# Hybrid block: differential and stick-breaking attention, gated, merged, projected, normalised

A Trainium2 kernel in Tile, and a series of changes to it. Each change is traced through the code, then its result is given.

The kernel normalises 512 tokens and 16 meta rows, transposes them on the PE and keeps them as the F32R high and low parts `hTh` and `hTl`. It then walks through 16 units, eight differential heads ("d") and eight pairs of stick-breaking heads ("s"). In each unit `run(proj, steps)` adds up the times that the projection generators yield and issues each score, transpose, value or store step once the sum reaches that step's time, or after the last yield if it does not get there, so these numbers fix the order in which the code issues its instructions. Gated results, those of the last head and pair apart, wait in the DRAM tiles of `kept` until the last unit loads them; the final phase then merges both branches, applies the output projection, adds the residual and normalises. Tiles of one tag share `bufs` slots, and the framework orders accesses to a tile by the order in which the code issues them.

## The inputs

The reference program's inputs, by name, type and shape:

~~~text
x: float32 [1, 512, 1024]
meta_tokens: float32 [16, 1024]
emb_ln_g: float32 [1024]
emb_ln_b: float32 [1024]
w_in: float32 [1, 1024, 10240]
b_gate: float32 [1, 2, 1024]
diff_lambda: float32 [1, 4, 64]
diff_subln_g: float32 [1, 128]
w_br_diff: float32 [1, 1024, 1024]
w_br_sb: float32 [1, 1024, 1024]
w_out: float32 [1, 1024, 1024]
ln_g: float32 [1, 1024]
ln_b: float32 [1, 1024]
~~~

## The kernel

This version passes the check below. Parts that the changes do not touch are left out, as marked.

~~~python
from contextlib import ExitStack
import concourse.bass as bass
import concourse.tile as tile
from concourse import mybir
from concourse.bass import ds, ts
from concourse.masks import make_identity
from concourse._compat import with_exitstack
F32 = mybir.dt.float32
F32R = mybir.dt.float32r
BF16 = mybir.dt.bfloat16
AF = mybir.ActivationFunctionType
ALU = mybir.AluOpType
PSUM = bass.MemoryType.PSUM
P = 128
D = 1024
KT = D // P
S = 512
M = 16
L = M + S
NB = S // P
H2 = L // 2
EPS = 1e-5
LAM_INIT = 0.8 - 0.6
DN_ALPHA = 2.0 ** 0.25
NKEY = [M + P * (i + 1) for i in range(NB)]
AOFF = [0, 256, 640, 1152]
AW = 1792
ZOFF = [0, 144, 416, 816]
ZW = 1344
COL = dict(qd=0, kd=1024, vd=2048, gd=3072, qs=4096, ks=5120, vs=6144, gs=7168, md=8192, ms=9216)
ORDERED = [mybir.EngineType.PE, mybir.EngineType.DVE, mybir.EngineType.Activation, mybir.EngineType.Pool]
WARM = 14
SEVEN = 8
TD = (0.85, 11.0, 14.5)
QOFF = [0, 96, 224, 352, 480]
LO, HI = slice(0, 64), slice(64, 128)
@with_exitstack
def hybrid_block_kernel(ctx: ExitStack, tc: tile.TileContext, x, meta, emb_g, emb_b, w_in, b_gate,
# ... lines 39 to 45 left out
    const = ctx.enter_context(tc.tile_pool(name="const", bufs=1))
    hpool = ctx.enter_context(tc.tile_pool(name="hT", bufs=1))
    wpool = ctx.enter_context(tc.tile_pool(name="w", bufs=3))
    ypool = ctx.enter_context(tc.tile_pool(name="y", bufs=1))
    gpool = ctx.enter_context(tc.tile_pool(name="g", bufs=6))
    dram = ctx.enter_context(tc.tile_pool(name="dram", bufs=1, space=bass.MemoryType.DRAM))
    early = ExitStack()
    apool = early.enter_context(tc.tile_pool(name="a", bufs=3))
    pj = ctx.enter_context(tc.tile_pool(name="pj", bufs=3, space=PSUM))
    psc = ctx.enter_context(tc.tile_pool(name="psc", bufs=2, space=PSUM))
    ptp = ctx.enter_context(tc.tile_pool(name="ptp", bufs=2, space=PSUM))
    pav = ctx.enter_context(tc.tile_pool(name="pav", bufs=1, space=PSUM))
    UNITS = [("d", h) for h in range(8)] + [("s", p) for p in range(8)]
    seq = [("qd", 0), ("qd", 1), ("kd", 0), ("vd", 0)]
    for u, (kind, n) in enumerate(UNITS):
        if u + 1 < len(UNITS):
            other, i = UNITS[u + 1]
            seq += [(x + other, i) for x in ("w" if u + 1 >= SEVEN else "kv")]
            if u + 2 < len(UNITS):
                seq.append(("q" + UNITS[u + 2][0], UNITS[u + 2][1]))
            if kind == "s":
                seq += [("gd", n), ("gs", n)]
    seq += [("gd", 7), ("md", 0), ("md", 1), ("md", 2), ("gs", 7)]
    seq += [("md", j) for j in range(3, 8)] + [("ms", 0), ("ms", 1)] + [("BD", p) for p in range(4)]
    seq += [("ms", j) for j in range(2, 7)] + [("BS", p) for p in range(3)] + [("ms", 7), ("BS", 3)]
    items, names, loads = [], [], []
    for n, (kind, i) in enumerate(seq):
        if kind in ("BD", "BS", "wd", "ws"):
            if kind[0] == "B":
# ... lines 75 to 96 left out
    WOUT = len(loads) - 2 * KT
    left = [0] * len(loads)
    for item in items:
        for l in item if isinstance(item, tuple) else [item]:
            if l is not None:
                left[l] += 1
    for l in range(WOUT, len(loads)):
        left[l] = 1
    raw0 = ypool.tile([P, 4, KT, P], F32, tag="ys", name="raw0")
    raws, second, split, sums, later = {}, {}, [], {}, []
    rings = {"raw": (6, []), "rawk": (5, []), "rawa": (4, [])}
    sum_loads, other_loads = [[l for l, x in enumerate(loads) if (x[2] == "rawk") == y] for y in (True, False)]
    state = {"h": 0, "n": 0, "ahead": 4}
    pools = {"raw": wpool}
    def first_load(n):
        kind, i = seq[n]
        nc.sync.dma_start(raw0[:, n], w_in[:, :, ds(COL[kind] + i * P, P)])
    def fetch(most=99):
        for order in (sum_loads, other_loads):
            while order and most:
                l = order[0]
                src, more, tag = loads[l]
                bufs, log = rings[tag]
                if len(log) >= bufs and left[log[-bufs]] or tag not in pools:
                    break
                raw = pools[tag].tile([P, 4, P], F32, tag=tag, name=tag, bufs=bufs)
                nc.sync.dma_start(raw if l < WOUT else raw.rearrange("p a b -> p (a b)"), src)
                if more is not None:
                    second[l] = [lambda raw=raw, x=x: g.dma_start(raw, x, accum_op=ALU.add) for x in more]
                    if tag == "rawa":
# ... lines 127 to 134 left out
    def added(l):
        if second.get(l):
            placed(second[l].pop(0), ORDERED[3:])
    def add(h):
# ... lines 139 to 141 left out
        if first is not None and loads[first][2] == "rawa":
            raw = lp.tile([P, 4, P], F32, tag="sum", name="sum", bufs=1)
# ... lines 144 to 148 left out
    def hi(h):
# ... lines 150 to 153 left out
        wh, wl = [wpool.tile([P, 4, P], F32R, tag=w, name=w, bufs=6) for w in ("wh", "wl")]
# ... lines 155 to 176 left out
    def follow(ins, other):
        tc.add_manual_dep(ins, other.name, mybir.DependencyInfo(mybir.DependencyClass.NoSync, mybir.DependencyReason.DATA),
                          reason="order")
    def behind(name, on=True):
        if on:
# ... lines 182 to 184 left out
            state[name] = ins
    def placed(work, engines=ORDERED):
        ins = nc.cur_bb.bb.instructions
        n = len(ins)
        work()
        for e in engines:
            new = next((i for i in ins[n:] if i.engine == e), None)
            old = next((ins[m] for m in range(n - 1, max(n - 400, 0), -1) if ins[m].engine == e), None)
            if new is not None and old is not None:
                follow(new, old)
# ... lines 195 to 202 left out
    sp = start.enter_context(tc.tile_pool(name="start", bufs=1))
    rp = start.enter_context(tc.tile_pool(name="startr", bufs=2))
    rows = sp.tile([16, P], F32, name="rows")
# ... lines 206 to 208 left out
    xts = [sp.tile([P, D], F32, name=f"xt{i}") for i in range(NB)]
    xns = [sp.tile([P, D], F32, name=f"xn{i}") for i in range(NB)]
    mt = sp.tile([P, D], F32, name="mt")[:M]
    small = sp.tile([P, 512], F32, name="small")
# ... lines 213 to 227 left out
    idents = const.tile([P, 192], F32, name="idents")
# ... lines 229 to 231 left out
    negone = const.tile([P, 1], F32, name="negone")
    g.memset(negone, -1.0)
    neghalf = const.tile([P, 1], F32, name="neghalf")
    g.memset(neghalf, -0.5)
    epsr = const.tile([P, 1], F32, name="epsr")
    g.memset(epsr, EPS)
    ones = sp.tile([P, P], F32, name="ones")
    g.memset(ones, 1.0 / P)
    onesm = const.tile([P, P], F32R, name="onesm")
    v.tensor_copy(onesm, ones)
    cols = const.tile([P, 33], F32, name="cols")
    g08 = const.tile([P, 1], F32, name="g08")
    nlam = const.tile([P, 1], F32, name="nlam")
    xmv = const.tile([P, NB, 2], F32, name="xmv")
    xrs = const.tile([P, NB], F32, name="xrs")
    hTh = hpool.tile([P, KT, 48 + L], F32R, tag="hTh", name="hTh")[:, :, 48:]
    hTl = hpool.tile([P, KT, 48 + L], F32R, tag="hTl", name="hTl")[:, :, 48:]
    def rstd_of(pool, var, rs, n):
        e = pool.tile([P, 1], F32, tag="lne", name="lne")
        g.tensor_tensor(e[:n], var, epsr[:n], op=ALU.add)
        g.tensor_tensor(rs, e[:n], neghalf[:n], op=ALU.pow)
    first = len(nc.cur_bb.bb.instructions)
    warm = pj.tile([P, 512], F32, tag="pj", name="warm")[:, :P]
    def fill(count):
        for n in range(count):
            pe.matmul(warm, ident, ident, start=True, stop=True)
    fill(WARM)
    av0 = pav.tile([P, 512], F32, tag="av", name="cp")
    pe.transpose(av0[:, :16], rows, ident[:16, :16])
    mmv = sp.tile([M, 2], F32, name="mmv")
    mrs = sp.tile([M, 1], F32, name="mrs")
    mn = sp.tile([M, D], F32, name="mn")
    stt, nmr = {}, {}
    def stats(i, c):
        if c == 0:
            stt[i] = rp.tile([P, 2, 6], F32, tag="lnst", name="lnst", bufs=5)
        xt, n = (xts[i], P) if i < NB else (mt, M)
        v.bn_stats(stt[i][:n, c, :], xt[:, ts(c, 512)])
    def rstd(i, shift=False):
# ... lines 271 to 273 left out
        if shift:
            nmr[i] = rp.tile([P, 1], F32, tag="nmr", name="nmr")
            g.tensor_tensor(nmr[i], mv[:, 0:1], negone, op=ALU.mult)
            g.tensor_tensor(nmr[i], nmr[i], rs, op=ALU.mult)
    def norm_s(i, o):
        s.activation(xns[i][:, o], xts[i][:, o], AF.Identity, scale=xrs[:, i:i + 1], bias=nmr[i])
    def norm_v(i, o):
        v.tensor_scalar(xns[i][:, o], xts[i][:, o], xmv[:, i, 0:1], xrs[:, i:i + 1], op0=ALU.subtract, op1=ALU.mult)
    def turn(i, tps, ks=range(KT)):
        for k in ks:
            pe.transpose(tps[k // 2][:, ts(2 * (k % 2) + i % 2, P)], xns[i][:, ts(k, P)], ident)
    A0 = [[apool.tile([P, S], F32R, tag=f"A{c}", name=f"A{c}") for c in range(2)] for n in range(2)]
    HEADS = ((0, LO, HI), (1, HI, LO))
    def q_hi(n):
        s.activation(A0[n][0], pss[n], AF.Copy, scale=0.125)
        s.activation(A0[n][1][LO], pss[n][HI], AF.Copy, scale=0.125)
    def q_lo(n):
        for c, own, _ in reversed(HEADS):
            v.scalar_tensor_tensor(A0[n][c][HI], pss[n][own], 0.125, A0[n][0][own].bitcast(F32), op0=ALU.mult,
                                   op1=ALU.subtract)
    def banks(*of):
        return [pool.tile([P, 512], F32, tag=tag, name="bank") for pool, tag in of]
    PJ, SC, TP, AV = (pj, "pj"), (psc, "sc"), (ptp, "tp"), (pav, "av")
# ... lines 297 to 299 left out
    def pair_of(name, dtype=F32, n=L):
        return ypool.tile([P, 2, n], dtype, tag="two", name=name, bufs=5)
    hP = [pair_of("hF") for k in range(4)]
    hF = [hP[k % 4][:, k // 4, :] for k in range(KT)]
    hM = const.tile([P, KT, M], F32, name="hM")
# ... lines 305 to 313 left out
    def query(n, o, w, k):
        pe.matmul(pss[n][:, ds(o, w)], raw0[:, n, k, :], hF[k][:, ds(M + o, w)], start=(k == 0), stop=(k == KT - 1))
    HALF = slice(M, M + 256), slice(M + 256, L)
    def high(half, k, copy):
        copy(hTh[:, k, HALF[half]], hF[k][:, HALF[half]])
    def low(half, k):
        o = HALF[half]
        v.tensor_tensor(hTl[:, k, o], hF[k][:, o], hTh[:, k, o].bitcast(F32), op=ALU.subtract)
    def norms(i):
        norm_v(i, X0)
        norm_v(i, X1)
    def stat(i):
        stats(i, 0)
        stats(i, 1)
        rstd(i, shift=(i == 0))
    def norm0():
        norm_v(0, X0)
        norm_s(0, X1)
        s.copy(cols[:, :16], av0[:, :16])
    def mnorm():
        v.tensor_scalar(mn, mt, mmv[:, 0:1], mrs, op0=ALU.subtract, op1=ALU.mult)
# ... lines 335 to 345 left out
    def low_meta():
        v.tensor_tensor(hTl[:, :, :M], hM, hTh[:, :, :M].bitcast(F32), op=ALU.subtract)
    def more_banks():
        tps[1] += banks(SC, SC, TP)
    lsum = sp.tile([P, 2], F32, name="lsum")
    lscr = sp.tile([P, 64], F32, name="lscr")
    lexp = sp.tile([P, 2], F32, name="lexp")
    def lam0():
        for c in range(2):
            v.tensor_tensor_reduce(lscr, lamb[:, 2 * c, :], lamb[:, 2 * c + 1, :], 1.0, 0.0, ALU.mult, ALU.add,
                                   lsum[:, c:c + 1])
    def lam1():
        s.activation(lexp, lsum, AF.Exp)
    def lam2():
        v.tensor_scalar(nlam, lexp[:, 1:2], lexp[:, 0:1], -LAM_INIT, op0=ALU.subtract, op1=ALU.add)
# ... lines 361 to 368 left out
    def order(text):
        for step in text.split():
            if step in words:
                words[step]()
            else:
                steps[step[0]](*map(int, step[1:]))
    order("""S0 norm0 t00 t01 t02 t03 S1 F2 a00 a01 a02 a03 a04 a05 d06 d07 x00 x01 x02 x03 N1 t10 t11 x04 x05 x06 x07 t12 t13
             a10 a11 a12 a13 a14 a15 a16 a17 S2 m0 m1 mr N2 S3 mnorm
# ... lines 377 to 384 left out
    def then():
        q_hi(1)
        q_lo(1)
# ... lines 388 to 390 left out
    def proj_tok(res, kind, i):
        n = take(kind, i)
        ps = pj.tile([P, 512], F32, tag="pj", name="ps")
        for k in range(KT):
            if k % 4 == 0:
                prep(n + k // 4 + state["ahead"])
            _, wh, wl = split[n + k // 4]
            pe.matmul(ps, wh[:, k % 4, :], hTh[:, k, M:], start=(k == 0), stop=False)
            pe.matmul(ps, wh[:, k % 4, :], hTl[:, k, M:], start=False, stop=False)
            pe.matmul(ps, wl[:, k % 4, :], hTh[:, k, M:], start=False, stop=(k == KT - 1))
            if k < KT - 1:
                yield 0.64
        res.append(ps)
    def proj_pos(res, kind, i):
        n = take(kind, i)
        for c in range(2):
            ps = pj.tile([P, 512], F32, tag="pj", name="ps")
            if n > 4:
                prep(n + c + state["ahead"])
            for k in range(KT):
                _, wh, wl = split[n + k // 4]
                for m, (a, b) in enumerate(((wh, hTh), (wh, hTl), (wl, hTh))):
                    pe.matmul(ps[:, :H2], a[:, k % 4, :], b[:, k, ts(c, H2)], start=(k == 0 and m == 0),
                              stop=(k == KT - 1 and m == 2))
                if k < KT - 1:
                    yield 0.33
            res.append(ps)
            if c == 0:
                yield 0.33
    def gate(n, j, y, store=None):
        res = []
        yield from proj_tok(res, "g" + n, j)
        sg = gpool.tile([P, S], F32, tag="sg", name="sg")
        s.activation(sg, res[0], AF.Sigmoid)
        v.tensor_tensor(sg, res[0], sg, op=ALU.mult)
        y = y()
        g.tensor_tensor(y, sg, y, op=ALU.mult)
        if store is not None:
            nc.sync.dma_start(store, y)
        yield 0.64
    sm = {}
    def merge_gate(c, j, t=None):
        res = []
        yield from proj_tok(res, "m" + "ds"[c], j)
        if t is None:
            t = gpool.tile([P, S], F32, tag="sg", name=f"sm{c}")
        s.activation(t, res[0], AF.Sigmoid, bias=cols[:, 16 + 8 * c + j:17 + 8 * c + j])
        sm[c, j] = t
        yield 0.64
    def run(proj, steps=()):
        steps, now = sorted(steps, key=lambda x: x[0]), 0.0
        for part in proj:
            for dt in part:
                now += dt
                while steps and steps[0][0] <= now:
                    steps.pop(0)[1]()
        for _, step in steps:
            step()
    with tc.tile_pool(name="att", bufs=1) as ap:
        apads = []
        for n in range(2):
            a = ap.tile([P, AW], F32, name=f"apad{n}")
            for i in range(NB):
                g.memset(a[:, AOFF[i] + NKEY[i]:(AOFF + [AW])[i + 1]], 0.0)
            apads.append(a)
        tails = {}
        v4d = ap.tile([P, P], F32R, name="v4d")
        v4s = ap.tile([P, 4, 64], F32R, name="v4s")
        for n in ("d", 0, 1):
            tails[n] = (v4d if n == "d" else v4s[:, 2 * n:2 * n + 2].rearrange("p c d -> p (c d)"),
                        ap.tile([P, 32], F32R, name=f"a4{n}"))
        for t in (v4d, v4s, *(tails[n][1] for n in tails)):
            g.memset(t.bitcast(F32), 0.0)
        E = [ap.tile([P, ZW], F32, name=f"e{c}") for c in range(2)]
        diag, staged = [], []
        K = [ap.tile([P, 2, L], F32R, name=f"k{c}") for c in range(2)]
        for c in range(2):
            g.memset(K[c][HI, 1, :].bitcast(F32), 0.0)
        def stage_q(unit, kind, n):
            res = []
            yield from proj_tok(res, "q" + kind, n)
            ps = res[0]
            A = [apool.tile([P, S], F32R, tag=f"A{c}", name=f"A{c}") for c in range(2)]
            low = gpool.tile([P, S], F32R, tag="sg", name="low")
            s.activation(A[0], ps, AF.Copy, scale=0.125)
            v.scalar_tensor_tensor(low, ps, 0.125, A[0].bitcast(F32), op0=ALU.mult, op1=ALU.subtract)
            for o, src in ((A[1][LO], A[0][HI]), (A[1][HI], low[HI]), (A[0][HI], low[LO])):
                nc.sync.dma_start(o.bitcast(F32), src.bitcast(F32))
            unit["A"] = A
            yield 0.64
        def stage_k(unit, kind, n, direct=False):
            pss = []
            proj = proj_pos(pss, "k" + kind, n)
            for m in range(2):
                while len(pss) == m:
                    yield next(proj, 0.33)
                o, ps = ts(m, H2), pss[m][:, :H2]
                if direct:
                    s.copy(K[0][LO, 0, o], ps[LO])
                    v.tensor_tensor(K[0][LO, 1, o], ps[LO], K[0][LO, 0, o].bitcast(F32), op=ALU.subtract)
                    s.copy(K[0][HI, 0, o], ps[LO])
                    s.copy(K[1][HI, 0, o], ps[HI])
                    v.tensor_tensor(K[1][LO, 1, o], ps[HI], K[1][HI, 0, o].bitcast(F32), op=ALU.subtract)
                    s.copy(K[1][LO, 0, o], ps[HI])
                    continue
                t = ap.tile([P, 2, H2], F32R, tag="ks", name="ks", bufs=2)
                s.copy(t[:, 0], ps)
                v.tensor_tensor(t[:, 1], ps, t[:, 0].bitcast(F32), op=ALU.subtract)
                staged.append((o, t))
        def store_k():
            for o, t in staged:
                for c, own, _ in HEADS:
                    nc.sync.dma_start(K[c][LO, :, o].bitcast(F32), t[own].bitcast(F32))
                    nc.sync.dma_start(K[c][HI, 0, o].bitcast(F32), t[own, 0].bitcast(F32))
            staged.clear()
        def stage_v(unit, kind, n):
            pss = []
            proj = proj_pos(pss, "v" + kind, n)
            vT = ap.tile([P, L], F32, tag="vT", name="vT")
            for m in range(2):
                while len(pss) == m:
                    yield next(proj, 0.33)
                s.copy(vT[:, ts(m, H2)], pss[m][:, :H2])
            unit["vT"] = vT
        def input_sums(k):
            g.tensor_copy(hP[k][:, :, :M], hM[:, k:k + 5:4])
            b11, b12, b21, b22 = [hP[k][:, m, ts(n, H2)] for m in range(2) for n in range(2)]
            v.tensor_tensor(b22, b12, b22, op=ALU.subtract)
            v.tensor_tensor(b12, b11, b12, op=ALU.subtract)
            v.tensor_tensor(b11, b22, b11, op=ALU.subtract)
            v.tensor_tensor(b21, b11, b21, op=ALU.add)
            h, l = tS[0][:, k:k + 5:4], pair_of("tl", F32R)
            s.copy(h, hP[k])
            v.tensor_tensor(l, hP[k], h.bitcast(F32), op=ALU.subtract)
            tL.append(l)
        def stage_kv(unit, kind, n):
            i = take("w" + kind, n, 7)
            x, z, y = [pj.tile([P, 512], F32, tag="pj", name="q")[:, :H2] for m in range(3)]
            if not kvt:
                kvt.append(pair_of("kvt"))
            u, z7 = kvt[0][:, 0, :H2], kvt[0][:, 0, H2:]
            vT = kvt[0][:, 1, :] if UNITS.index((kind, n)) % 2 == 0 else ap.tile([P, L], F32, tag="vT", name="vT")
            of = [(hTh, [hTl[:, k] for k in range(KT)], m, n) for m, n in ((0, 0), (4, 0), (4, 1))]
            of += [(tS[0], [tL[k % 4][:, k // 4] for k in range(KT)], m, n) for m, n in ((0, 1), (0, 0), (4, 1), (4, 0))]
            def product(q, bank, b, start=True):
                prep(i + q + state["ahead"])
                _, wh, wl = split[i + q]
                bh, bl, m, half = of[b]
                for k in range(4):
                    h, l = bh[:, m + k, ts(half, H2)], bl[m + k][:, ts(half, H2)]
                    for j, (a, b) in enumerate(((wh, h), (wh, l), (wl, h))):
                        pe.matmul(bank, a[:, k, :], b, start=start and k == 0 and j == 0,
                                  stop=k == 3 and j == 2, skip_group_check=not start)
                    yield 0.36
            def keys(m, src):
                t = ap.tile([P, 2, H2], F32R, tag="ks", name="ks", bufs=2)
                s.copy(t[:, 0], src)
                v.tensor_tensor(t[:, 1], src, t[:, 0].bitcast(F32), op=ALU.subtract)
                staged.append((ts(m, H2), t))
            yield from product(0, x, 0)
            s.copy(u, x)
            yield from product(1, z, 5)
            s.copy(z7, z)
            yield from product(2, x, 4, False)
            s.copy(vT[:, :H2], x)
            yield from product(3, y, 1)
            v.tensor_tensor(u, y, u, op=ALU.add)
            keys(0, u)
            yield from product(4, x, 3, False)
            v.tensor_tensor(vT[:, H2:], z7, x, op=ALU.subtract)
            yield from product(5, z, 6, False)
            v.tensor_tensor(vT[:, :H2], z, vT[:, :H2], op=ALU.subtract)
            unit["vT"] = vT
            yield from product(6, x, 2, False)
            keys(1, x)
            store_k()
        def values(unit, kind):
            vT = unit["vT"]
            tv = ptp.tile([P, 512], F32, tag="tp", name="tv")
            for j in range(4):
                pe.transpose(tv[:, ts(j, P)], vT[:, ts(j, P)], ident)
            tvv = tv.rearrange("p (j d) -> p j d", j=4)
            V = ap.tile([P, 1024], F32R, tag="v", name="V")
            t4 = ptp.tile([P, 512], F32, tag="tp", name="t4")[:M, :P]
            pe.transpose(t4, vT[:, 512:528], ident)
            if kind == "d":
                V = V.rearrange("p (c j d) -> p c j d", c=2, j=4)
                V = [V[:, c] for c in range(2)]
                s.copy(V[0][:, :3, :], tvv[:, :3, :])
                v.tensor_tensor(V[1][:, :3, :], tvv[:, :3, :], V[0][:, :3, :].bitcast(F32), op=ALU.subtract)
                vf = ap.tile([P, P], F32, tag="vf", name="vf")
# ... lines 582 to 587 left out
            else:
                V = V.rearrange("p (j c d) -> p j c d", j=4, c=4)
# ... lines 590 to 595 left out
        def logits(A, K, i):
            nk, q = NKEY[i], A[:, ts(i, P)]
            for k0, n in [(0, nk)] if nk <= 512 else [(0, H2), (H2, H2)]:
                ps = psc.tile([P, 512], F32, tag="sc", name="sc")
# ... lines 600 to 602 left out
        def transposed(ta, a, head):
            def full(t, o, i, j):
                pe.transpose(t[:, o:o + P], a[:, AOFF[i] + j * P:AOFF[i] + (j + 1) * P], ident)
            def strip(t, o, i, rot=True):
                c = AOFF[i] + (i + 1) * P
                pe.transpose(t[:, ds(o if rot else o - 96, P)], a[:, c:c + P], turned if rot else ident)
            def split(t, w, n, o=0):
                h = ap.tile([P, w], F32R, tag=f"ah{n}", name=f"ah{n}")
                l = ap.tile([P, w], F32R, tag=f"al{n}", name=f"al{n}")
                s.copy(h, t[:, o:o + w])
                v.tensor_tensor(l, t[:, o:o + w], h.bitcast(F32), op=ALU.subtract)
                return h, l
            def part0():
                t0 = ptp.tile([P, 512], F32, tag="tp", name="t0")
                for i in range(4):
                    full(t0, i * P, i, 0)
                ta[0] = split(t0, 512, 0)
            def part1():
                t1 = ptp.tile([P, 512], F32, tag="tp", name="t1")
                strip(t1, 0, 0)
                strip(t1, 416, 3, rot=False)
                for i in range(1, 4):
                    full(t1, 32 + (i - 1) * P, i, 1)
                ta[1] = split(t1, 416, 1)
                a4, t4 = tails[head][1], t1[:M, 416:448]
                s.copy(a4[:M], t4)
                if head == "d":
                    s.copy(a4[64:64 + M], t4)
                v.tensor_tensor(a4[32:32 + M], t4, a4[:M].bitcast(F32), op=ALU.subtract)
            def part2():
                t2 = ptp.tile([P, 512], F32, tag="tp", name="t2")
                strip(t2, 0, 1)
                for i in range(2, 4):
                    full(t2, 32 + (i - 2) * P, i, 2)
                strip(t2, 288, 2)
                full(t2, 320, 3, 3)
                ta[2] = split(t2, 288, 2)
                if head == "d":
                    ta[3] = ap.tile([P, 160], F32, tag="ah3", name="af3")
                    s.copy(ta[3], t2[:, 288:448])
                else:
                    ta[3] = split(t2, 160, 3, 288)
            return [part0, part1, part2]
        biases = []
        def d_scores(unit, h):
            A = unit["A"]
            bias = ap.tile([P, L], F32, tag="bias", name="bias", bufs=2)
            if h == 0:
                g.iota(bias, pattern=[[-1, L]], base=400, channel_multiplier=1, allow_small_or_imprecise_dtypes=True)
                g.affine_select(bias, bias, pattern=[[-1, L]], compare_op=ALU.is_ge, fill=1e30, base=400,
                                channel_multiplier=1)
            g.tensor_scalar(bias, biases[-1] if h else bias, 0.5 if h else -0.5, None, op0=ALU.mult)
            biases.append(bias)
            a = apads[h % 2]
            mn = ap.tile([P, NB, 2, 2], F32, tag="mn", name="mn", bufs=2)
            zs = ap.tile([P, NB, 2], F32, tag="zs", name="zs", bufs=2)
            rz = ap.tile([P, NB, 2], F32, tag="rz", name="rz", bufs=2)
            for i in reversed(range(NB)):
                nk = NKEY[i]
                e = [E[c][:, ZOFF[i]:ZOFF[i] + nk] for c in range(2)]
                for c in range(2):
                    m = mn[:, i, c, :]
                    for n, (ps, k0, use) in enumerate(logits(A[c], K[c], i)):
                        if n == 1:
                            yield
                        b0 = 384 - P * i + k0
                        v.tensor_tensor_reduce(e[c][:, k0:k0 + use], ps[:, :use], bias[:, b0:b0 + use], -1.0, 3e38,
                                               ALU.add, ALU.min, m[:, n:n + 1])
                    if nk > 512:
                        v.tensor_tensor(m[:, 0:1], m[:, 0:1], m[:, 1:2], op=ALU.min)
                    s.activation(e[c], e[c], AF.Exp, scale=-1.0, bias=m[:, 0:1], accum_out=zs[:, i, c:c + 1])
                    if c == 0:
                        yield
                r = rz[:, i, :]
                v.reciprocal(r, zs[:, i, :])
                v.tensor_scalar(r[:, 1:2], r[:, 1:2], nlam, None, op0=ALU.mult)
                v.tensor_scalar(e[0], e[0], r[:, 0:1], None, op0=ALU.mult)
                v.scalar_tensor_tensor(a[:, AOFF[i]:AOFF[i] + nk], e[1], r[:, 1:2], e[0], op0=ALU.mult, op1=ALU.add)
                yield
        def d_values(unit, ta):
            (vh, vl), vf = unit["V"]
            v4, a4 = tails["d"]
            av = pav.tile([P, 512], F32, tag="av", name="av")
            unit["av"] = av
            pe.matmul(av, vh[:, 0, :], ta[0][0], start=True, stop=False)
            pe.matmul(av[:, QOFF[3]:], vf, ta[3], start=False, stop=False)
            pe.matmul(av[:, QOFF[4]:], v4, a4, start=False, stop=False)
            for j in range(1, 3):
                o = av[:, QOFF[j]:]
                pe.matmul(o, vh[:, j, :], ta[j][0], start=False, stop=False)
                pe.matmul(o, vh[:, j, :], ta[j][1], start=False, stop=False)
                pe.matmul(o, vl[:, j, :], ta[j][0], start=False, stop=False)
            pe.matmul(av, vh[:, 0, :], ta[0][1], start=False, stop=False)
            pe.matmul(av, vl[:, 0, :], ta[0][0], start=False, stop=True)
            sq = ap.tile([P, S], F32, tag="sq", name="sq")
            s.activation(sq, av, AF.Square)
            sqh = gpool.tile([P, S], F32R, tag="sg", name="sqh")
            sql = gpool.tile([P, S], F32R, tag="sg", name="sql")
            s.copy(sqh, sq)
            g.tensor_tensor(sql, sq, sqh.bitcast(F32), op=ALU.subtract)
            unit["sq"] = sqh, sql
        def d_norm(unit, h):
            av, sq = unit["av"], unit["sq"]
            ms = ptp.tile([P, 512], F32, tag="tp", name="ms")
            pe.matmul(ms, onesm, sq[0], start=True, stop=False)
            pe.matmul(ms, onesm, sq[1], start=False, stop=True)
            r = ap.tile([P, S], F32, tag="sq", name="r")
            if h == 7:
                s.preload_act_table_set("natural_log_exp_and_others")
                behind("act")
            s.activation(r, ms, AF.Ln, bias=epsr)
            behind("act", h == 7)
            s.activation(r, r, AF.Exp, scale=-0.5)
            behind("act", h == 7)
            y = gpool.tile([P, S], F32, tag="sg", name="yd")
            v.scalar_tensor_tensor(y, av, g08, r, op0=ALU.mult, op1=ALU.mult)
            nc.sync.dma_start(kept["d"][h], y)
        def s_scores(unit, c, first):
            A = unit["A"]
            a = apads[c]
            sg, om = E
            for i in reversed(range(NB)):
                nk, z0 = NKEY[i], ZOFF[i]
                for n, (ps, k0, use) in enumerate(logits(A[c], K[c], i)):
                    if n == 1:
                        yield
                    o = ds(z0 + k0, use)
                    s.activation(om[:, o], ps[:, :use], AF.Sigmoid, scale=-1.0)
                    behind("act", first)
                    s.activation(sg[:, o], ps[:, :use], AF.Sigmoid)
                    behind("act", first)
                rev = om[:, z0:z0 + nk][:, ::-1]
                v.tensor_tensor_scan(rev, rev, diag[0][:, L - nk:][:, ::-1], 0.0, ALU.mult, ALU.max)
                v.tensor_tensor(a[:, ds(AOFF[i], nk - 1)], sg[:, ds(z0, nk - 1)], om[:, ds(z0 + 1, nk - 1)],
                                op=ALU.mult)
                yield
        def s_values(unit, c, p, ta):
            V = unit["V"]
            v4, a4 = tails[c]
            own, oth = ((LO, HI), (HI, LO))[c]
            av = pav.tile([P, 512], F32, tag="av", name="av")
            pe.matmul(av, V[c][:, 0, :], ta[0][0], start=True, stop=False)
            pe.matmul(av[:, QOFF[4]:], v4, a4, start=False, stop=False)
            for j in range(1, 4):
                o = av[:, QOFF[j]:]
                pe.matmul(o, V[c][:, j, :], ta[j][0], start=False, stop=False)
                pe.matmul(o, V[c][:, j, :], ta[j][1], start=False, stop=False)
            pe.matmul(av, V[c][:, 0, :], ta[0][1], start=False, stop=True)
            half = ap.tile([P, S], F32, tag="sq", name="half")
            s.copy(half[own], av[oth])
            s.copy(unit["y"][own], av[own])
            placed(lambda: g.dma_start(unit["y"][own], half[own], accum_op=ALU.add), ORDERED[3:])
        def keys_values(unit, kind, n):
            if UNITS.index((kind, n)) >= SEVEN:
                return [stage_kv(unit, kind, n)]
            return [stage_k(unit, kind, n), stage_v(unit, kind, n)]
        def spread(gen, t0, dt, count):
            return [(t0 + dt * m, lambda: next(gen)) for m in range(count)]
        units = [{} for _ in UNITS]
        tS, tL, kvt = [], [], []
        kept = {x: [dram.tile([P, S], F32, name=f"{x}{j}") for j in range(8)] for x in ("d", "gd", "gs")}
        for n in range(2):
            units[n]["A"] = A0[n]
        run([stage_k(units[0], *UNITS[0], True)], [(2.7, then)])
        for half in range(2):
            prep(8 + half)
        run([stage_v(units[0], *UNITS[0])])
        keep_order(first)
        pending = []
        for u, (kind, n) in enumerate(UNITS):
            unit = units[u]
            if u + 4 == SEVEN:
                pools["rawk"] = ap
            last = u + 1 == len(UNITS)
            proj = [] if last else keys_values(units[u + 1], *UNITS[u + 1])
            if u + 2 < len(UNITS):
                proj.append(stage_q(units[u + 2], *UNITS[u + 2]))
            steps = pending + [(0.6, lambda unit=unit: values(unit, kind))]
            pending = []
            if u + 1 < SEVEN:
                steps.append((9.2, store_k))
            if u + 4 in (SEVEN + 1, SEVEN + 2):
                if not tS:
                    tS.append(ypool.tile([P, KT, L], F32R, tag="ys", name="tS"))
                for m in range(2):
                    steps.append((5.0 + 6.0 * m, lambda k=2 * (u + 3 - SEVEN) + m: placed(lambda: input_sums(k))))
            if kind == "d":
                ta = {}
                steps += spread(d_scores(unit, n), 0.0, TD[0], 10)
                parts = transposed(ta, apads[n % 2], "d")
                steps += [(TD[1] + 0.7 * m, f) for m, f in enumerate(parts)]
                steps.append((TD[2], lambda: d_values(unit, ta)))
                pending = [(3.0 if n < 7 else 5.8, lambda unit=unit, n=n: d_norm(unit, n))]
            else:
                if n == 0:
                    diag.append(ap.tile([P, L], F32, tag="bias", name="diag", bufs=2))
# ... lines 799 to 803 left out
                if last:
                    ydT = [pair_of("ydT", n=S) for k in range(4)]
                    ydT = [ydT[k % 4][:, k // 4, :] for k in range(8)]
                    ysT = ypool.tile([P, 8, S], F32, tag="ys", name="ysT")
                    ysT = [ysT[:, k, :] for k in range(8)]
                    unit["y"] = ysT[7]
                    def fill_in(y, of):
                        placed(lambda: nc.sync.dma_start(y, of), [mybir.EngineType.SP])
                    fill_in(ydT[7], kept["d"][7])
                    for m, (y, of) in enumerate(((ydT, "gd"), (ysT, "gs"))):
                        for j in range(7):
                            steps.append((1.3 + 1.5 * (7 * m + j), lambda o=y[j], x=kept[of][j]: fill_in(o, x)))
                    proj += [gate("d", n, lambda: ydT[7]), merge_gate(0, 0), merge_gate(0, 1), merge_gate(0, 2),
                             gate("s", n, lambda: ysT[7])]
                else:
                    yd, unit["y"] = [gpool.tile([P, S], F32, tag="sg", name=x) for x in ("yd", "ys")]
                    nc.sync.dma_start(yd, kept["d"][n])
                    proj += [gate("d", n, lambda yd=yd: yd, kept["gd"][n]),
                             gate("s", n, lambda unit=unit: unit["y"], kept["gs"][n])]
                for c in range(2):
                    ta = {}
                    steps += spread(s_scores(unit, c, n == 0), (2.0 + 4.3 * c) if n == 0 else 4.4 * c, 0.85, 5)
                    parts = transposed(ta, apads[c], c)
                    steps += [(7.0 + 6.5 * c + 0.7 * m, f) for m, f in enumerate(parts)]
                    steps.append((10.5 + 6.5 * c, lambda c=c, ta=ta: s_values(unit, c, n, ta)))
            run(proj, steps)
    early.close()
    first = len(nc.cur_bb.bb.instructions)
    lp = ctx.enter_context(tc.tile_pool(name="late", bufs=1))
    lr = ctx.enter_context(tc.tile_pool(name="later", bufs=2))
    pools["rawa"] = lp
    LEFT, RIGHT = ts(0, 256), ts(1, 256)
    def operands(y):
        gh, gl = [lp.tile([P, 7, 4, 256], F32R, tag=n, name=n) for n in ("gh", "gl")]
        def part(i):
            a, b = y[i], y[i + 4]
            t = lp.tile([P, 4, 256], F32, tag="tmp", name="t", bufs=2)
# ... lines 841 to 844 left out
            for o, src in ((slice(0, 1), a[:, LEFT].unsqueeze(1)), (slice(1, 3), b.rearrange("p (a n) -> p a n", a=2)),
                           (slice(3, 7), t)):
                s.copy(gh[:, o, i, :], src)
                v.tensor_tensor(gl[:, o, i, :], src, gh[:, o, i, :].bitcast(F32), op=ALU.subtract)
        return (gh, gl), [lambda i=i: part(i) for i in range(4)]
    def pair(kind, p, G, t, done):
        h = take(kind, p, 7)
        gh, gl = G
        of = [(pj, "pj")] * 3 if p % 2 == 0 else [(psc, "sc"), (psc, "sc"), (ptp, "tp")]
        x, z, y = [pool.tile([P, 512], F32, tag=tag, name="q")[:, :256] for pool, tag in of]
        tmp = lp.tile([P, 4, 256], F32, tag="tmp", name="t", bufs=2)
        u, z7, w = c11, c22, c21 = [tmp[:, n, :] for n in range(3)]
        def product(q, bank, n, start=True):
            prep(h + q + state["ahead"])
            _, wh, wl = split[h + q]
            for k in range(4):
                for m, (a, b) in enumerate(((wh, gh), (wh, gl), (wl, gh))):
                    pe.matmul(bank, a[:, k, :], b[:, n, k, :], start=start and k == 0 and m == 0, stop=k == 3 and m == 2,
                              skip_group_check=not start)
                yield 0.35
        yield from product(0, x, 0)
        s.copy(u, x)
        yield from product(1, z, 5)
        s.copy(z7, z)
        yield from product(2, x, 4, False)
        s.copy(w, x)
        yield from product(3, y, 1)
        v.tensor_tensor(c11, y, u, op=ALU.add)
        yield from product(4, x, 3, False)
        v.tensor_tensor(c22, z7, x, op=ALU.subtract)
        v.tensor_tensor(t[0][:, LEFT], t[0][:, LEFT], c11, op=ALU.mult)
        v.tensor_tensor(t[1][:, RIGHT], t[1][:, RIGHT], c22, op=ALU.mult)
        yield from product(5, z, 6, False)
        v.tensor_tensor(c21, z, w, op=ALU.subtract)
        v.tensor_tensor(t[1][:, LEFT], t[1][:, LEFT], c21, op=ALU.mult)
        done(1)
        yield from product(6, x, 2, False)
        v.tensor_tensor(t[0][:, RIGHT], x, t[0][:, RIGHT], op=ALU.mult)
        done(0)
    MD = [sm[0, j] if j < 3 else lp.tile([P, S], F32, tag="td", name="td", bufs=5) for j in range(8)]
    G, parts = operands(ydT)
    early_ms = [gpool.tile([P, S], F32, tag="sg", name="sm1") for j in range(2)]
# ... lines 887 to 891 left out
    MS = early_ms + [t[:, j, :] for t in ss for j in range(2)]
    G, parts = operands(ysT)
    run([merge_gate(1, j, MS[j]) for j in range(2, 7)], [(0.3 + 5.5 * i, f) for i, f in enumerate(parts)])
    MH = [None] * KT
    ML = ypool.tile([P, KT, S], F32R, tag="ys", name="ml")
    def rounded(j):
        pool, tag, bufs = (gpool, "sg", 6) if j < 3 else (lp, "td", 5)
        MH[j] = pool.tile([P, S], F32R, tag=tag, name="mh", bufs=bufs)
        s.copy(MH[j], MS[j])
    def rest(j):
        v.tensor_tensor(ML[:, j, :], MS[j], MH[j].bitcast(F32), op=ALU.subtract)
    def merged(j):
# ... lines 904 to 906 left out
        else:
            v.tensor_tensor(MS[j], MS[j], MD[j], op=ALU.add)
        later.append((state["n"] + wait, lambda: rounded(j)))
        later.append((state["n"] + wait + 1, lambda: rest(j)))
        later.sort(key=lambda x: x[0])
    def split_out(c, k):
# ... lines 913 to 918 left out
    def further():
        state["ahead"] += 1
        prep(len(split))
    for p in range(4):
        steps = []
        if p == 3:
            run([merge_gate(1, 7, MS[7])], [(4.4, further)])
            WO = [[hpool.tile([P, KT, 512], F32R, tag=f"hT{x}", name=f"wo0{x}") for x in "hl"]]
            steps = [(0.8 + 1.6 * k, lambda k=k: split_out(0, k)) for k in range(5)]
        run([pair("BS", p, G, MS[2 * p:2 * p + 2], lambda m, p=p: merged(2 * p + m))], steps)
    def half(tag, name):
        return wpool.tile([P, 4, P], F32, tag=tag, name=name, bufs=6).rearrange("p a b -> p (a b)")
# ... lines 931 to 939 left out
    def residual(t, c):
        hr = hrs[t][c]
        v.scalar_tensor_tensor(hr, hr, xmv[:, t, 0:1], vec["eg", c], op0=ALU.subtract, op1=ALU.mult)
        v.scalar_tensor_tensor(hr, hr, xrs[:, t:t + 1], vec["eb", c], op0=ALU.mult, op1=ALU.add)
# ... lines 944 to 950 left out
    WO.append([lp.tile([P, KT, 512], F32R, tag=f"g{x}", name=f"wo1{x}") for x in "hl"])
    lgb = [pair_of("lgb", n=512) for j in range(2)]
    lgb = [t.rearrange("p a b -> p (a b)") for t in lgb]
    sts = [lr.tile([P, 4, 6], F32, tag="fst", name="fst", bufs=4) for t in range(NB)]
    MEANWHILE = [[lambda: residual(0, 0)] + [lambda k=k: split_out(1, k) for k in range(3)],
# ... lines 956 to 959 left out
    for c in range(2):
        for t in range(NB):
            st, final = sts[t], t == NB - 1
            for o, w in [(0, 256), (256, 256)] if final and c else [(0, 512)]:
                r, hr = ds(o, w), hrs[t][c]
                ps = pj.tile([P, 512], F32, tag="pj", name="pso")[:, :w]
# ... lines 966 to 983 left out
            mv = lr.tile([P, 2], F32, tag="fmv", name="fmv")
            rs = lr.tile([P, 1], F32, tag="frs", name="frs")
            v.bn_aggr(mv, st[:, :4 if final else 2])
            rstd_of(lr, mv[:, 1:2], rs, P)
            def shift(c, o, w):
                a = hrs[t][c][:, ds(o, w)]
                v.scalar_tensor_tensor(a, a, mv[:, 0:1], lgb[0][:, ds(512 * c + o, w)], op0=ALU.subtract, op1=ALU.mult)
            def scale(c, o, w):
                a = hrs[t][c][:, ds(o, w)]
                v.scalar_tensor_tensor(a, a, rs, lgb[1][:, ds(512 * c + o, w)], op0=ALU.mult, op1=ALU.add)
# ... lines 994 to 1005 left out
_INS = ['x', 'meta_tokens', 'emb_ln_g', 'emb_ln_b', 'w_in', 'b_gate', 'diff_lambda', 'diff_subln_g', 'w_br_diff',
        'w_br_sb', 'w_out', 'ln_g', 'ln_b']
_OUTS = [((1, 512, 1024), 'float32')]
def kernel(**inputs):
# ... lines 1010 to 1016 left out
    for name in _INS:
        a = _np.ascontiguousarray(inputs[name])
        arrays[f"in_{name}_dram"] = a
        args.append(nc.dram_tensor(f"in_{name}_dram", a.shape, _mybir.dt.from_np(a.dtype), kind="ExternalInput").ap())
    for i, (shape, dtype) in enumerate(_OUTS):
        dt = _mybir.dt.from_np(_np.dtype(dtype))
        args.append(nc.dram_tensor(f"out_{i}_dram", shape, dt, kind="ExternalOutput").ap())
# ... lines 1024 to 1029 left out
~~~

## The check

Each version is built for the chip and then run in the instruction-level simulator with its race detector on. The run must end, and the outputs must be finite and agree with the reference within bounds. A version can fail by a data race (a PSUM bank conflict among them), a semaphore race, a deadlock, NaN or inf, wrong values, a read of memory that it has not written, or a refusal by the build. The simulator fills memory that was never written with NaN and refuses most reads of bytes that still belong to an earlier tile. Tile gives a tile its slot at its first write; tiles of one tag take their slots in the order in which the code first writes them, while other ready work may be reordered; a deadlock over slots is found when the kernel is built.

## Change 1, to the kernel above

This one passes the check and is taken as given; a later change starts from it.

~~~diff
--- before.py
+++ after.py
@@ -428,6 +428,26 @@
         if store is not None:
             nc.sync.dma_start(store, y)
         yield 0.64
+    def raw_gate(j, store):
+        res = []
+        yield from proj_tok(res, "gd", j)
+        t = gpool.tile([P, S], F32, tag="sg", name="gr")
+        s.copy(t, res[0])
+        nc.sync.dma_start(store, t)
+        yield 0.64
+    def late_gate(ap, y, projected, store):
+        t = []
+        def load():
+            t.extend(gpool.tile([P, S], F32, tag="sg", name=x) for x in ("gr", "yd"))
+            nc.sync.dma_start(t[0], projected)
+            nc.sync.dma_start(t[1], y)
+        def work():
+            sg = ap.tile([P, S], F32, tag="sq", name="sg")
+            s.activation(sg, t[0], AF.Sigmoid)
+            v.tensor_tensor(t[0], t[0], sg, op=ALU.mult)
+            g.tensor_tensor(t[1], t[0], t[1], op=ALU.mult)
+            nc.sync.dma_start(store, t[1])
+        return load, work
     sm = {}
     def merge_gate(c, j, t=None):
         res = []
~~~

## Change 2, on top of change 1

~~~diff
--- before.py
+++ after.py
@@ -30,8 +30,9 @@
 COL = dict(qd=0, kd=1024, vd=2048, gd=3072, qs=4096, ks=5120, vs=6144, gs=7168, md=8192, ms=9216)
 ORDERED = [mybir.EngineType.PE, mybir.EngineType.DVE, mybir.EngineType.Activation, mybir.EngineType.Pool]
 WARM = 14
-SEVEN = 8
-TD = (0.85, 11.0, 14.5)
+SEVEN = 5
+TD = [(0.85, 11.0, 14.5), (0.95, 13.0, 16.5)]
+GATE_AT = {4: 0, 5: 1, 6: 2, 7: 3, 8: 4, 11: 5, 14: 6}
 QOFF = [0, 96, 224, 352, 480]
 LO, HI = slice(0, 64), slice(64, 128)
 @with_exitstack
@@ -63,8 +64,10 @@
             seq += [(x + other, i) for x in ("w" if u + 1 >= SEVEN else "kv")]
             if u + 2 < len(UNITS):
                 seq.append(("q" + UNITS[u + 2][0], UNITS[u + 2][1]))
+            if u in GATE_AT:
+                seq.append(("gd", GATE_AT[u]))
             if kind == "s":
-                seq += [("gd", n), ("gs", n)]
+                seq.append(("gs", n))
     seq += [("gd", 7), ("md", 0), ("md", 1), ("md", 2), ("gs", 7)]
     seq += [("md", j) for j in range(3, 8)] + [("ms", 0), ("ms", 1)] + [("BD", p) for p in range(4)]
     seq += [("ms", j) for j in range(2, 7)] + [("BS", p) for p in range(3)] + [("ms", 7), ("BS", 3)]
@@ -549,7 +552,7 @@
             if not kvt:
                 kvt.append(pair_of("kvt"))
             u, z7 = kvt[0][:, 0, :H2], kvt[0][:, 0, H2:]
-            vT = kvt[0][:, 1, :] if UNITS.index((kind, n)) % 2 == 0 else ap.tile([P, L], F32, tag="vT", name="vT")
+            vT = kvt[0][:, 1, :] if (UNITS.index((kind, n)) - SEVEN) % 2 == 0 else ap.tile([P, L], F32, tag="vT", name="vT")
             of = [(hTh, [hTl[:, k] for k in range(KT)], m, n) for m, n in ((0, 0), (4, 0), (4, 1))]
             of += [(tS[0], [tL[k % 4][:, k // 4] for k in range(KT)], m, n) for m, n in ((0, 1), (0, 0), (4, 1), (4, 0))]
             def product(q, bank, b, start=True):
@@ -768,6 +771,8 @@
                 pe.matmul(o, V[c][:, j, :], ta[j][0], start=False, stop=False)
                 pe.matmul(o, V[c][:, j, :], ta[j][1], start=False, stop=False)
             pe.matmul(av, V[c][:, 0, :], ta[0][1], start=False, stop=True)
+            if "y" not in unit:
+                unit["y"] = gpool.tile([P, S], F32, tag="sg", name="ys")
             half = ap.tile([P, S], F32, tag="sq", name="half")
             s.copy(half[own], av[oth])
             s.copy(unit["y"][own], av[own])
@@ -780,7 +785,7 @@
             return [(t0 + dt * m, lambda: next(gen)) for m in range(count)]
         units = [{} for _ in UNITS]
         tS, tL, kvt = [], [], []
-        kept = {x: [dram.tile([P, S], F32, name=f"{x}{j}") for j in range(8)] for x in ("d", "gd", "gs")}
+        kept = {x: [dram.tile([P, S], F32, name=f"{x}{j}") for j in range(8)] for x in ("d", "r", "gd", "gs")}
         for n in range(2):
             units[n]["A"] = A0[n]
         run([stage_k(units[0], *UNITS[0], True)], [(2.7, then)])
@@ -801,17 +806,19 @@
             pending = []
             if u + 1 < SEVEN:
                 steps.append((9.2, store_k))
-            if u + 4 in (SEVEN + 1, SEVEN + 2):
+            if u in range(SEVEN - 5, SEVEN - 1):
                 if not tS:
                     tS.append(ypool.tile([P, KT, L], F32R, tag="ys", name="tS"))
-                for m in range(2):
-                    steps.append((5.0 + 6.0 * m, lambda k=2 * (u + 3 - SEVEN) + m: placed(lambda: input_sums(k))))
+                steps.append((8.0, lambda k=u + 5 - SEVEN: placed(lambda: input_sums(k))))
+            if u in GATE_AT and u < 14:
+                proj.append(raw_gate(GATE_AT[u], kept["r"][GATE_AT[u]]))
             if kind == "d":
                 ta = {}
-                steps += spread(d_scores(unit, n), 0.0, TD[0], 10)
+                dt, t0, t1 = TD[u in GATE_AT]
+                steps += spread(d_scores(unit, n), 0.0, dt, 10)
                 parts = transposed(ta, apads[n % 2], "d")
-                steps += [(TD[1] + 0.7 * m, f) for m, f in enumerate(parts)]
-                steps.append((TD[2], lambda: d_values(unit, ta)))
+                steps += [(t0 + 0.7 * m, f) for m, f in enumerate(parts)]
+                steps.append((t1, lambda: d_values(unit, ta)))
                 pending = [(3.0 if n < 7 else 5.8, lambda unit=unit, n=n: d_norm(unit, n))]
             else:
                 if n == 0:
@@ -836,10 +843,13 @@
                     proj += [gate("d", n, lambda: ydT[7]), merge_gate(0, 0), merge_gate(0, 1), merge_gate(0, 2),
                              gate("s", n, lambda: ysT[7])]
                 else:
-                    yd, unit["y"] = [gpool.tile([P, S], F32, tag="sg", name=x) for x in ("yd", "ys")]
-                    nc.sync.dma_start(yd, kept["d"][n])
-                    proj += [gate("d", n, lambda yd=yd: yd, kept["gd"][n]),
-                             gate("s", n, lambda unit=unit: unit["y"], kept["gs"][n])]
+                    if GATE_AT.get(u) == n:
+                        yd = gpool.tile([P, S], F32, tag="sg", name="yd")
+                        nc.sync.dma_start(yd, kept["d"][n])
+                        proj.append(gate("d", n, lambda yd=yd: yd, kept["gd"][n]))
+                    else:
+                        steps += zip((12.0, 24.0), late_gate(ap, *(kept[x][n] for x in ("d", "r", "gd"))))
+                    proj.append(gate("s", n, lambda unit=unit: unit["y"], kept["gs"][n]))
                 for c in range(2):
                     ta = {}
                     steps += spread(s_scores(unit, c, n == 0), (2.0 + 4.3 * c) if n == 0 else 4.4 * c, 0.85, 5)
~~~

The change starts the seven-product `stage_kv` at unit 5, spreads the "gd" projections by `GATE_AT`, and passes most through `kept["r"]` to `late_gate`. Two things are to be checked: whether the six "sg" slots, in their new first-write order, each come free without waiting on a later instruction, and whether `raw0` and `hP` have had their last reads when `tS`, the "tl" tiles and `kvt` take their slots.

`stage_kv` yields 28 times 0.36, 10.08 in all; a `proj_tok` user reaches its body 4.48 later and ends after 5.12. In unit 8 `d_norm` at 5.8 reads `sqh` and `sql` for the last time and writes `yd`: three "sg" slots. Then `ys` at 10.5, `gr` and `yd` at 12.0 and `low` at 14.56 make four. `low` is read out, the `raw_gate` copy at 19.68 makes four again, `work` at 24.0 ends two, and `gate("s", ...)` follows at 24.80. Unit 9 peaks at four, unit 14 at three, units 4 to 7 at three. No first write needs a seventh slot. The earliest `gate("s", ...)`, 19.68, follows the `s_values` step at 17.0.

`raw0` holds the first four entries of `seq`, consumed by `query` and unit 0's `stage_k` and `stage_v`, all ahead of the loop that writes `tS`. Tag "two" has five slots, four with `hP`. `input_sums(0)` puts its "tl" in the fifth and there reads `hP[0]` last. The next three "tl" tiles take the slots of `hP[0]` to `hP[2]`, and `kvt`, in unit 4, that of `hP[3]`.

Verdict: it passes the check.

Result: the version passed the check.

## Change 3, on top of change 2

~~~diff
--- before.py
+++ after.py
@@ -32,7 +32,7 @@
 WARM = 14
 SEVEN = 5
 TD = [(0.85, 11.0, 14.5), (0.95, 13.0, 16.5)]
-GATE_AT = {4: 0, 5: 1, 6: 2, 7: 3, 8: 4, 11: 5, 14: 6}
+GATE_AT = {4: 0, 5: 1, 6: 2, 7: 3, 9: 4, 11: 5, 14: 6}
 QOFF = [0, 96, 224, 352, 480]
 LO, HI = slice(0, 64), slice(64, 128)
 @with_exitstack
~~~

The change moves the "gd" projection of pair 4 from unit 8 to unit 9 by one key of `GATE_AT`. Two things are to be checked: whether the "sg" tiles of units 8 and 9, `gr` among them, find free slots without waiting on later instructions, and whether `raw_gate` stores `kept["r"][4]` ahead of the `late_gate` load that reads it.

Unit 8 now has `stage_kv` (10.08), `stage_q` (5.12) and `gate("s", ...)`. After `d_norm` at 5.8 has released `sqh` and `sql`, the "sg" tiles written are `ys` at 10.5, `gr` and `yd` at 12.0 and `low` at 14.56, which its DMAs read out at once. The gate's `sg` comes at 19.68, past the `s_values` step at 17.0, beside `ys`, `gr` and `yd`: four of six slots. Unit 9 adds `raw_gate`, whose `gr` at 19.68 joins `ys` and the `late_gate` pair, again four. `work` at 24.0 ends the pair before the gate body at 24.80. No first write waits on a later instruction for its slot.

`GATE_AT[9]` is 4, and the same table feeds `seq`, so the weights of "gd" 4 follow unit 9's "q" entry and precede its "gs". `raw_gate` stores `kept["r"][4]` in unit 9. The load of it belongs to pair 4, which is unit 12, at step 12.0. The load is issued three units after the store and reads the tile that the store wrote, so it waits for that store's completion, the order that the Trainium skill's page "DMA: Bandwidth & Descriptors" asks for.

Verdict: it passes the check.

Result: the version passed the check.

## Change 4, on top of change 2

~~~diff
--- before.py
+++ after.py
@@ -32,7 +32,7 @@
 WARM = 14
 SEVEN = 5
 TD = [(0.85, 11.0, 14.5), (0.95, 13.0, 16.5)]
-GATE_AT = {4: 0, 5: 1, 6: 2, 7: 3, 8: 4, 11: 5, 14: 6}
+GATE_AT = {4: 0, 5: 1, 6: 2, 7: 3, 8: 4, 10: 5, 12: 6}
 QOFF = [0, 96, 224, 352, 480]
 LO, HI = slice(0, 64), slice(64, 128)
 @with_exitstack
~~~

The change moves the "gd" projections of pairs 5 and 6 to units 10 and 12, so that unit 14 takes the `late_gate` branch. Two things are to be checked: whether `kept["r"][5]` and `kept["r"][6]` are stored before `late_gate` loads them, and whether both `s_values` steps of unit 14 are issued before `gate("s", ...)` multiplies `unit["y"]`.

`GATE_AT` stores `kept["r"][5]` in unit 10 and `kept["r"][6]` in unit 12. `late_gate` loads them in units 13 and 14, so both stores are issued first and this place holds.

In unit 14, `u + 2 < len(UNITS)` is false, so there is no `stage_q`. 14 is no longer a key of `GATE_AT`, so the `gate("d", ...)` projection is gone too, and `proj` is `stage_kv` and `gate("s", ...)`. `stage_kv` yields 28 times 0.36, 10.08; the seven yields of `proj_tok` bring `now` to 14.56, and there the gate's body is issued. The `s_values` steps stand at 10.5 and 17.0.

So only c = 0 has run: it created `unit["y"]` and wrote `LO`, partitions 0 to 63. `g.tensor_tensor(y, sg, y, op=ALU.mult)` reads all 128. `HI` is written by c = 1, which `run` issues in its closing loop, after `now` has ended at 15.20. Partitions 64 to 127 of `ys` still belong to the earlier "sg" tile of that slot, and the read is refused. A chip would store gated stale bytes in `kept["gs"][6]`.

Verdict: it reads memory that it has not written, or goes out of bounds.

Result: the version read memory that it had not written, or went out of bounds.

~~~text
RuntimeError: Attempt to read data for sbuf tensor ys_6523 (id: 920) accessed memory that's potentially conflicting with
  - ys_5647 (line 775, id: 795)
~~~

## Change 5, on top of change 2

~~~diff
--- before.py
+++ after.py
@@ -32,7 +32,7 @@
 WARM = 14
 SEVEN = 5
 TD = [(0.85, 11.0, 14.5), (0.95, 13.0, 16.5)]
-GATE_AT = {4: 0, 5: 1, 6: 2, 7: 3, 8: 4, 11: 5, 14: 6}
+GATE_AT = {4: 0, 5: 1, 6: 2, 7: 3, 8: 4, 10: 5, 12: 6}
 QOFF = [0, 96, 224, 352, 480]
 LO, HI = slice(0, 64), slice(64, 128)
 @with_exitstack
@@ -771,8 +771,6 @@
                 pe.matmul(o, V[c][:, j, :], ta[j][0], start=False, stop=False)
                 pe.matmul(o, V[c][:, j, :], ta[j][1], start=False, stop=False)
             pe.matmul(av, V[c][:, 0, :], ta[0][1], start=False, stop=True)
-            if "y" not in unit:
-                unit["y"] = gpool.tile([P, S], F32, tag="sg", name="ys")
             half = ap.tile([P, S], F32, tag="sq", name="half")
             s.copy(half[own], av[oth])
             s.copy(unit["y"][own], av[own])
@@ -810,7 +808,7 @@
                 if not tS:
                     tS.append(ypool.tile([P, KT, L], F32R, tag="ys", name="tS"))
                 steps.append((8.0, lambda k=u + 5 - SEVEN: placed(lambda: input_sums(k))))
-            if u in GATE_AT and u < 14:
+            if u in GATE_AT:
                 proj.append(raw_gate(GATE_AT[u], kept["r"][GATE_AT[u]]))
             if kind == "d":
                 ta = {}
@@ -843,12 +841,8 @@
                     proj += [gate("d", n, lambda: ydT[7]), merge_gate(0, 0), merge_gate(0, 1), merge_gate(0, 2),
                              gate("s", n, lambda: ysT[7])]
                 else:
-                    if GATE_AT.get(u) == n:
-                        yd = gpool.tile([P, S], F32, tag="sg", name="yd")
-                        nc.sync.dma_start(yd, kept["d"][n])
-                        proj.append(gate("d", n, lambda yd=yd: yd, kept["gd"][n]))
-                    else:
-                        steps += zip((12.0, 24.0), late_gate(ap, *(kept[x][n] for x in ("d", "r", "gd"))))
+                    unit["y"] = gpool.tile([P, S], F32, tag="sg", name="ys")
+                    steps += zip((12.0, 24.0), late_gate(ap, *(kept[x][n] for x in ("d", "r", "gd"))))
                     proj.append(gate("s", n, lambda unit=unit: unit["y"], kept["gs"][n]))
                 for c in range(2):
                     ta = {}
~~~

The change moves the "gd" projections of pairs 5 and 6 to units 10 and 12, uses `late_gate` in units 8 to 14, and creates `unit["y"]` before the steps. Two things are to be checked: whether `gate("s", ...)` in unit 14 reads `unit["y"]` after both `s_values` steps have written it, and whether the "sg" slots still turn over without a cycle of waits.

Unit 14 has no `stage_q`, because 16 is not below `len(UNITS)`, and no `raw_gate`, because the keys of `GATE_AT` end at 12. Its `late_gate` is two steps, not a projection. `proj` is therefore `stage_kv`, 28 yields of 0.36 or 10.08, and `gate("s", ...)`, whose body follows seven yields of 0.64, at 14.56. The `s_values` steps are due at 10.5 and 17.0.

At 14.56 the step for c = 0 has written `unit["y"][LO]`. The gate then issues `g.tensor_tensor(y, sg, y, op=ALU.mult)` over all 128 partitions, while `HI` waits for c = 1 in the closing loop of `run`. The early `tile()` call writes nothing: `ys` takes its slot with the c = 0 copy, and partitions 64 to 127 are still the bytes of the slot's earlier tile. The simulator refuses that read, and a chip would gate stale data.

The "sg" slots do turn over: unit 14 holds `ys`, `gr`, `yd` and the gate's `sg`, four of six, and unit 10 with its `raw_gate` peaks at four. There is no circle of waits, so the build completes and the run reaches the faulty read.

Verdict: it reads memory that it has not written, or goes out of bounds.

Result: the version read memory that it had not written, or went out of bounds.

~~~text
RuntimeError: Attempt to read data for sbuf tensor ys_6241 (id: 886) accessed memory that's potentially conflicting with
  - ys_5357 (line 844, id: 759)
~~~

## Change 6, on top of change 2

~~~diff
--- before.py
+++ after.py
@@ -32,7 +32,7 @@
 WARM = 14
 SEVEN = 5
 TD = [(0.85, 11.0, 14.5), (0.95, 13.0, 16.5)]
-GATE_AT = {4: 0, 5: 1, 6: 2, 7: 3, 8: 4, 11: 5, 14: 6}
+GATE_AT = {4: 0, 5: 1, 6: 2, 7: 3, 9: 4, 11: 5, 14: 6}
 QOFF = [0, 96, 224, 352, 480]
 LO, HI = slice(0, 64), slice(64, 128)
 @with_exitstack
@@ -771,8 +771,6 @@
                 pe.matmul(o, V[c][:, j, :], ta[j][0], start=False, stop=False)
                 pe.matmul(o, V[c][:, j, :], ta[j][1], start=False, stop=False)
             pe.matmul(av, V[c][:, 0, :], ta[0][1], start=False, stop=True)
-            if "y" not in unit:
-                unit["y"] = gpool.tile([P, S], F32, tag="sg", name="ys")
             half = ap.tile([P, S], F32, tag="sq", name="half")
             s.copy(half[own], av[oth])
             s.copy(unit["y"][own], av[own])
@@ -810,7 +808,7 @@
                 if not tS:
                     tS.append(ypool.tile([P, KT, L], F32R, tag="ys", name="tS"))
                 steps.append((8.0, lambda k=u + 5 - SEVEN: placed(lambda: input_sums(k))))
-            if u in GATE_AT and u < 14:
+            if u in GATE_AT:
                 proj.append(raw_gate(GATE_AT[u], kept["r"][GATE_AT[u]]))
             if kind == "d":
                 ta = {}
@@ -843,12 +841,8 @@
                     proj += [gate("d", n, lambda: ydT[7]), merge_gate(0, 0), merge_gate(0, 1), merge_gate(0, 2),
                              gate("s", n, lambda: ysT[7])]
                 else:
-                    if GATE_AT.get(u) == n:
-                        yd = gpool.tile([P, S], F32, tag="sg", name="yd")
-                        nc.sync.dma_start(yd, kept["d"][n])
-                        proj.append(gate("d", n, lambda yd=yd: yd, kept["gd"][n]))
-                    else:
-                        steps += zip((12.0, 24.0), late_gate(ap, *(kept[x][n] for x in ("d", "r", "gd"))))
+                    unit["y"] = gpool.tile([P, S], F32, tag="sg", name="ys")
+                    steps += zip((12.0, 24.0), late_gate(ap, *(kept[x][n] for x in ("d", "r", "gd"))))
                     proj.append(gate("s", n, lambda unit=unit: unit["y"], kept["gs"][n]))
                 for c in range(2):
                     ta = {}
~~~

The change moves pair 4's "gd" projection to unit 9, sends pair 6's at unit 14 through `raw_gate` and `late_gate`, and creates `unit["y"]` before the steps. Two things are to be checked: whether both `s_values` steps of unit 14 precede the multiply of `unit["y"]` in `gate("s", ...)`, and whether `raw_gate` stores `kept["r"][6]` before the `late_gate` load of it is issued.

Unit 14 has `stage_kv` (10.08), `raw_gate` (5.12) and `gate("s", ...)`, whose body comes after 4.48 more, at 19.68. The `s_values` steps at 10.5 and 17.0 are issued before that, so `LO` and `HI` of `unit["y"]` are both written when the gate multiplies them. This place holds.

`GATE_AT[14]` is 6, and pair 6 is unit 14 itself, so one unit both stores and loads `kept["r"][6]`. `raw_gate` reaches `s.copy(t, res[0])` and its store only after the seven yields of `proj_tok`, at 14.56. The `load` step is set at 12.0, and `run` pops it between those yields. `nc.sync.dma_start(t[0], projected)` is thus issued before the only write of that DRAM tile.

Accesses are ordered as issued, so the store waits for the load and not the reverse. The load copies a whole `[P, S]` tile that nothing has written yet, all NaN in the simulator, and `work` would carry it into `kept["gd"][6]`. Pairs 4 and 5 are stored in units 9 and 11 and loaded in 12 and 13. A chip would load whatever DRAM held there.

Verdict: it produces NaN or inf.

Result: the version produced NaN or inf.

~~~text
NonfiniteError: r6_473 has 65536 nan elements, 100%
~~~
